# A change to a kernel

A Trainium2 kernel in raw Bass. Each change is traced through the code before it is run; then its result is given, and at the end why.

## The inputs

From the reference program:

~~~python
D_MODEL = 1024
BATCH = 1
SEQ = 512
DEPTH = 2
HEAD_DIM = 64
SB_HEADS = 4
MLA_HEADS = 4
RWKV_HEADS = 8
SB_WIDTH = SB_HEADS * HEAD_DIM
MLA_WIDTH = MLA_HEADS * HEAD_DIM
RWKV_WIDTH = RWKV_HEADS * HEAD_DIM
MIX_WIDTH = SB_WIDTH + MLA_WIDTH + RWKV_WIDTH
MLA_Q_LORA = 192
MLA_KV_LORA = 128
MLA_NOPE_DIM = 64
MLA_ROPE_DIM = 32
MLA_V_DIM = HEAD_DIM
ROPE_THETA = 10000.0
RWKV_DECAY_LORA = 64
RWKV_AAA_LORA = 64
RWKV_GATE_LORA = 128
RWKV_GN_EPS = 64e-5
SB_COLS = 3 * SB_WIDTH
MLA_COLS = MLA_Q_LORA + MLA_KV_LORA + MLA_ROPE_DIM
RWKV_COLS = 3 * RWKV_WIDTH + RWKV_DECAY_LORA + RWKV_AAA_LORA + RWKV_GATE_LORA
IN_COLS = SB_COLS + MLA_COLS + RWKV_COLS
D_FF = 2816
CONV_WIDTH = 3
Q_BLOCK = 128
LN_EPS = 1e-5
RMS_EPS = 1e-6
DEEPNORM_ALPHA = (2 * DEPTH) ** 0.25
DEEPNORM_BETA = (8 * DEPTH) ** -0.25
N_MIXERS = 2
N_LAYERS_A = (DEPTH + N_MIXERS - 1) // N_MIXERS
N_LAYERS_B = DEPTH // N_MIXERS
LRU_WIDTH = D_MODEL
LRU_HEADS = 4
CONV_WIDTH_2 = 4
LRU_C = 8.0
def setup_inputs(seed=0):
    out = dict(first_inputs(seed))
    for name, value in second_inputs(seed + 1).items():
        if name != "x":
            out[name + "_2"] = value
    return out
def setup_inputs(seed=0):
    import zlib
    import numpy as np
    out = dict(_drawn_inputs(seed))
    spreads = {}
    factors = {'mla_q_norm': 8.0,
     'mla_kv_norm': 8.0,
     'rwkv_w2': 8.0,
     'rwkv_a0': 7.211,
     'rwkv_k_k': 5.611,
     'rwkv_k_a': 4.78,
     'rwkv_gn_g': 8.0,
     'rwkv_gn_b': 8.0,
     'ffn_conv_b': 8.0,
     'norm_mix_g_2': 3.414,
     'lru_b_y_2': 8.0,
     'lru_b_in_2': 5.911,
     'lru_conv_b_2': 5.516,
     'lru_b_a_2': 8.0,
     'lru_b_x_2': 8.0,
     'lru_b_out_2': 22.199,
     'norm_ffn_g_2': 3.641,
     'pool_scale_2': 4.137}
    for name, (base, spread) in spreads.items():
        noise = np.random.default_rng([zlib.crc32(name.encode()), seed]).standard_normal(out[name].shape)
        drawn = base * np.exp(spread * noise) if base else spread * noise
        out[name] = __import__('jax').numpy.asarray(drawn.astype(out[name].dtype))
    for name, factor in factors.items():
        out[name] = (out[name] * factor).astype(out[name].dtype)
    return out
~~~

## The kernel

This version passes the check below. Parts that the changes do not touch are left out, as marked.

~~~python
from contextlib import ExitStack, contextmanager
import numpy as np
import concourse.bass as bass
from concourse import mybir
F32 = mybir.dt.float32
F32R = mybir.dt.float32r
BF16 = mybir.dt.bfloat16
I32 = mybir.dt.int32
ALU = mybir.AluOpType
ACT = mybir.ActivationFunctionType
AX_X = mybir.AxisListType.X
P = 128
S = 512
D = 1024
KT = D // P
CHUNK = KT * P
BLOCKS = S // P
DEPTH = 2
HD = 64
# ... lines 20 to 31 left out
C_MLA, C_SB, C_WAG = 0, 3, 9
C_UP, C_LORA = 11, 14
# ... lines 34 to 36 left out
C_WO = 26
C_FFN = []
# ... lines 39 to 50 left out
def uses_before(s, parity, special, both=()):
# ... lines 52 to 55 left out
    def __init__(self, pair0, use0, special, both=()):
        self.pair0, self.use0, self.special, self.both = pair0, use0, special, both
    def chunk(self, s, i=0):
        return self.pair0 * 2 + s + i * 2
    def landed(self, s, i=0):
        return (self.pair0 + s // 2 + i + 1) * 16
    def use(self, s, i=0):
        return self.bank(s, s % 2) + i
    def bank(self, s, parity):
        return self.use0[parity] + uses_before(s, parity, self.special, self.both)
def place1(layer):
    return Place(layer * (LC // 2), [layer * USES1[0], layer * USES1[1]], SPECIAL1,
                 BOTH1)
# ... lines 69 to 77 left out
    at, out = 0, {}
# ... lines 79 to 81 left out
    return out, at
# ... lines 83 to 89 stand in the diff
    c = np.zeros((P, NVC), np.float32)
    i, j = np.arange(P)[:, None], np.arange(P)[None, :]
    same = (i // HD) == (j // HD)
    def put(name, a, n=0):
        c[:, VC[name] + n:VC[name] + n + a.shape[1]] = a
    put("ident", (i == j))
    put("alpha", np.float32(ALPHA) * (i == j))
    put("neg_sb", np.where(j >= i, NEG, 0.0))
# ... lines 98 to 103 stand in the diff
    put("tri_incl", r <= t)
    put("upper_half", r < 32)
    put("lower_half", r >= 32)
# ... lines 107 to 124 left out
POOL_LOW = (1, 3, 5)
# ... lines 126 to 133 stand in the diff
def sums_before(k):
    return 2 + sum(SUMS[:k])
def sq_sums_before(k):
    return sum(SQ_SUMS[:k])
# ... lines 138 to 140 left out
def lows_before(k, turned=False):
    shared = len(POOL_LOW) * min(k, 3)
    return highs_before(k, turned) - shared
# ... lines 144 to 147 left out
def deferred_before(k):
    return sum(1 for d in DEFERRED if d < k)
# ... lines 150 to 154 left out
    def __init__(self, eng, sem, apart=None):
        self.eng, self.sem, self.base, self.n, self.apart = eng, sem, 0, 0, apart
# ... lines 157 to 159 left out
        wait = self.apart or type(self.eng).wait_ge
# ... lines 161 to 169 left out
def build(nc, x_in, stream, mod_stream, vecs1, vecs2, consts, bands, c_rows, out):
    ctx = ExitStack()
    with ctx:
# ... lines 173 to 175 left out
        def at(name, shape, offset, dt=F32):
            size = 4 * int(np.prod(shape[1:]))
            assert offset + size <= limit, (name, offset, size, limit)
            return nc.alloc_sbuf_tensor_at(name, shape, dt, offset=offset)
# ... lines 180 to 190 left out
        raw = sb("raw", [P, 2, CHUNK])
        wh = sb("wh", [P, 2, KT, P], F32R)
        wl = sb("wl", [P, 2, KT, P], F32R)
# ... lines 194 to 200 left out
        small = sb("small", [P, 16, 8])
        stat = sb("stat", [P, 4, 8])
        cc = sb("cc", [P, 4, 8])
        vcol = sb("vcol", [P, KT, 4], F32R)
        front_at = top[0]
        top[0] += 16384
        krv_at = top[0]
# ... lines 208 to 210 left out
        norm_sum = at("norm_sum", [P, S], krv_at)
        norm_sq = at("norm_sq", [P, S], krv_at + 2048)
        sq = at("sq", [P, 2, S], krv_at + 4096)
        nt = at("nt", [P, 2, S], krv_at + 12288)
        mean_t = at("mean_t", [P, S], krv_at + 8192)
# ... lines 216 to 221 stand in the diff
        r0 = top[0]
# ... lines 223 to 261 left out
        bl = rg("bl", [P, 2, 4, S])
# ... lines 263 to 279 left out
        lkT = rg("lkT", [P, 4, S])
# ... lines 281 to 289 left out
        pb = at("pb", [P, 2, 8, HD], decay_at)
# ... lines 291 to 297 left out
        hf = rg("hf", [P, 2, S])
        ua = rg("ua", [P, S + 4])
        cv = rg("cv", [P, S])
        gel = rg("gel", [P, S])
# ... lines 302 to 322 left out
        dbank = [ctx.enter_context(nc.psum_tensor(f"dense{i}", [P, S], F32)) for i in range(2)]
        aux = [ctx.enter_context(nc.psum_tensor(f"aux{i}", [P, S], F32)) for i in range(6)]
        def sem(name):
            return ctx.enter_context(nc.semaphore(name))
        def const(name, rows=slice(0, P), n=None, off=0):
            n = n if n is not None else dict(CONSTS)[name]
            return cst[rows, VC[name] + off:VC[name] + off + n]
        def vec(name, t, rows=slice(0, P)):
            return pv[rows, bass.ds(V1[name] + t, 1)]
# ... lines 332 to 338 left out
        hi_done = sem("hi_done")
        lo_done = sem("lo_done")
        pe_chunk = sem("pe_chunk")
        pe_half, hi_half, lo_half = sem("pe_half"), sem("hi_half"), sem("lo_half")
        bank_free = [sem("bank0_read"), sem("bank1_read")]
# ... lines 344 to 348 left out
        sq_ready, sums_tile, sums_pe = sem("sq_ready"), sem("sums_tile"), sem("sums_pe")
# ... lines 350 to 355 stand in the diff
        vtok_pe, vtok_ready = sem("vtok_pe"), sem("vtok_ready")
# ... lines 357 to 373 left out
        rkk_ready, bonus_pe, hats_ready = sem("rkk_ready"), sem("bonus_pe"), sem("hats_ready")
# ... lines 375 to 382 stand in the diff
        uw_pe, u_read0, u_read1 = sem("uw_pe"), sem("uw_read0"), sem("uw_read1")
# ... lines 384 to 386 left out
        wo_pe, sq_added = sem("wo_pe"), sem("sq_added")
# ... lines 388 to 397 left out
            sem("th_ready"), sem("a2_ready"), sem("m2_ready"), sem("m_ready"), sem("h_ready"))
# ... lines 399 to 405 stand in the diff
        NU = len(UNITS)
# ... lines 407 to 426 left out
        EXP_AT = range(16, 20)
# ... lines 428 to 434 stand in the diff
            pl = place1(k // 2)
            if k % 2:
                return bank_free[m % 2], pl.use(C_FFN[2][1] + m % 2, m // 2) + 1
            return bank_free[m % 2], pl.bank(C_WO + 5 + m // 2, m % 2)
# ... lines 439 to 505 left out
        def _(pe):
            def split_product(o, w, w_rows, k_rhs, first, last):
                (slot, cols), (h, l) = w, k_rhs
                a = wh[w_rows, slot].rearrange("p k m -> p (k m)")[:, cols:cols + P]
                b = wl[w_rows, slot].rearrange("p k m -> p (k m)")[:, cols:cols + P]
                pe.matmul(o, a, h, start=first, stop=False)
                pe.matmul(o, a, l, start=False, stop=False)
                return pe.matmul(o, b, h, start=False, stop=last)
# ... lines 514 to 548 left out
            def shared_low(tile_at, pool_at):
                def wait(k):
                    if k in POOL_LOW:
                        pe.wait_ge(xl_pool, pool_at + POOL_LOW.index(k) + 1)
                    else:
                        before = sum(1 for t in POOL_LOW if t < k)
                        pe.wait_ge(xl_ready, tile_at + k - before + 1)
                return wait
            def paired(pl, s, q, tile, order, h=xh, l=xl):
# ... lines 558 to 571 left out
                for j in range(2):
                    pe.wait_ge(lo_half, 2 * q + j + 1)
                    pe.wait_ge(bank_free[j], pl.use(s + j, 1))
                    for k in range(KT):
                        if k == 4:
                            pe.wait_ge(lo_done, pl.chunk(s + j, 1) + 1)
                        m = triple(s + j, k, h, l)
                    m.then_inc(pe_chunk, 1)
            def arriving(pl, s, q, count, tile, order=range(KT), h=xh, l=xl):
                paired(pl, s, q, tile, order, h, l)
                with pe.Fori(2, count // 2) as i:
# ... lines 583 to 590 stand in the diff
                    pe.wait_ge(sums_tile, sums_before(k) + 8)
                pe.matmul(aux[4 if square else 5][:], const("ones"),
                          norm_sq[:] if square else norm_sum[:], start=True, stop=True)\
                    .then_inc(sums_pe if square else mean_pe, 1)
# ... lines 595 to 603 stand in the diff
                        if half == 0:
                            pe.wait_ge(lo_done, pl.chunk(s + j) + 1)
# ... lines 606 to 633 stand in the diff
                                          (xh[:, t, :], xl[:, t, :]), t == 0, t == KT - 1)
                        if t == 3:
                            m.then_inc(pe_half, 1)
                        if t == KT - 1:
# ... lines 638 to 644 stand in the diff
                        m = triple(s + 2 + j, t)
# ... lines 646 to 652 stand in the diff
# ... lines 653 to 935 left out
            def inverses(L, pl):
# ... lines 937 to 963 left out
# ... lines 964 to 970 stand in the diff
# ... lines 971 to 997 left out
            def scan_chunks(L, b):
# ... lines 999 to 1005 stand in the diff
# ... lines 1006 to 1029 left out
                for p in range(4):
                    for e in range(2):
                        for c in range(2):
                            r, u = HALVES[c], uw[HALVES[c], s, 2 * p + e, 0, :]
# ... lines 1034 to 1040 stand in the diff
                            r = HALVES[c]
                            o = dbank[c][HALVES[e], p * HD:(p + 1) * HD]
                            m = pe.matmul(o, hats[r, 4, p, span(b, e)], lkT[r, p, span(b, e)],
# ... lines 1044 to 1079 left out
            for L in range(DEPTH):
                pl = place1(L)
                behind = 0
                if L == 0:
                    paired(pl, C_MLA, L * 2, in_turn(xl_ready, 0), range(KT))
# ... lines 1085 to 1091 stand in the diff
                for s in range(C_SB + 1 + behind, C_WAG + 1):
# ... lines 1093 to 1211 left out
            def pool_mix(g):
                pe.wait_ge(z_out, 4 * g + 4)
                for e in range(2):
# ... lines 1215 to 1218 left out
                    for s in range(BLOCKS):
                        z = z_tok[:, g, s, e * P:(e + 1) * P]
                        n = P if s == BLOCKS - 1 else P + 16
                        t = pe.matmul(o[:, s * P:s * P + n], z, band[:, 2 * g + (s == 0), 0:n],
                                      start=s == 0, stop=s == BLOCKS - 1, skip_group_check=True)
                    t.then_inc(pool_pe, 1)
# ... lines 1225 to 1231 stand in the diff
            norm_sums(6)
            pool_tokens(1)
            for j in range(2):
                pe.wait_ge(bank_free[j], pl.use(C_F1 + j))
# ... lines 1236 to 1238 left out
            pe.wait_ge(z_out, 4)
# ... lines 1240 to 1260 left out
        def _(act):
# ... lines 1262 to 1282 left out
            def rest(pl, s):
                slot = s % 2
                act.wait_ge(pe_chunk, pl.chunk(s) + 1)
                act.activation(wh[:, slot, 4:8].rearrange("p k m -> p (k m)"),
                               raw[:, slot, 4 * P:8 * P], ACT.Copy).then_inc(hi_done, 1)
            def square(k, m):
# ... lines 1289 to 1295 stand in the diff
                    act.wait_ge(sums_tile, sums_before(k) + m - 1)
                act.activation(sq[:, m % 2, :], x[:, m, :], ACT.Square).then_inc(sq_ready, 1)
            def squares(pl, k, s, m, i):
                act.wait_ge(bank_free[s % 2], pl.use(s, i) + 1)
                square(k, m)
            def norm_stats(k):
                act.wait_ge(var_ready, k + 1)
# ... lines 1303 to 1317 stand in the diff
                act.activation(vcol[:, :, 1], b, ACT.Copy).then_inc(vec_hi, 1)
            def ahead_hi(k, m, gain):
# ... lines 1320 to 1328 stand in the diff
                for m in range(KT):
                    act.wait_ge(n_mul, 8 * k + m + 1)
                    if k in IN_PLACE:
                        act.wait_ge(tile_used, 8 * in_place_before(k) + m + 1)
                    act.activation(xh[:, m, :], x[:, m, :], ACT.Identity, bias=vec(b, m))\
                        .then_inc(xh_ready, 1)
# ... lines 1335 to 1341 stand in the diff
                act.wait_ge(xl_ready, lows_before(k, True) + n + 1)
                act.activation(x[:, m, :], x[:, m, :], ACT.Identity, bias=vec(b, m))\
# ... lines 1344 to 1375 left out
            def projections(L, pl):
                behind = 2 if L and 1 in DEFERRED else 0
                if behind:
# ... lines 1379 to 1384 left out
                    for j in range(2):
                        rest(pl, C_MLA + 2 + j)
# ... lines 1387 to 1393 stand in the diff
                        shift_tile(1, n, "ln2_b")
                    act.wait_ge(vecs_ready, L + 1)
                else:
                    act.wait_ge(vecs_ready, L + 1)
                    early(pl, C_MLA, L * 2)
                    for j in range(2):
                        rest(pl, C_MLA + j)
                        act.activation(cq[:, j, :], dbank[j][:], ACT.Copy).then_inc(bank_free[j], 1)
# ... lines 1402 to 1608 left out
            def scan_chunks(L):
                act.wait_ge(inv_turned, L * 2 + 1)
                halves = XT[:].rearrange("q p (n t) -> q (p n) t", t=HD)
                act.activation(halves[:, :, 0:32], xT32[:], ACT.Copy,
                               scale=const("upper_half")).then_inc(xt_ready, 1)
                act.activation(halves[:, :, 32:64], xT32[:], ACT.Copy,
# ... lines 1615 to 1621 stand in the diff
                                   aux[2 + b % 2][:, 0:256].rearrange("q (h t) -> q h t", h=8),
                                   ACT.Copy, scale=const("lower_half")).then_inc(p_read, 1)
# ... lines 1624 to 1673 left out
            for L in range(DEPTH):
# ... lines 1675 to 1699 left out
                    turned_tiles(k, "ln1_b", pl, up, q)
# ... lines 1701 to 1705 left out
                for g, tiles in enumerate(GROUPS1):
                    up, down = C_FFN[g]
                    for i in range(tiles):
# ... lines 1709 to 1716 left out
                        else:
                            done(pl, up, i)
                        act.wait_ge(gel_ready, t)
# ... lines 1720 to 1726 stand in the diff
                        else:
                            src = TURNED[0] if early_chunks else dbank[0]
# ... lines 1729 to 1744 left out
                            shift_tile(k, i - 3, "ln1_b")
# ... lines 1746 to 1765 left out
            def modulated(k, bias, behind=None):
# ... lines 1767 to 1771 left out
                for m in range(KT):
                    act.wait_ge(n_mul, n0 + m + 1)
                    if behind is not None:
                        act.wait_ge(tile_used, 8 * in_place_before(k) + m + 1)
# ... lines 1776 to 1782 stand in the diff
# ... lines 1783 to 1785 left out
                act.activation(ua[:, 3:S + 3], dbank[j][:], ACT.Identity,
                               bias=vec2("b_in", m)).then_inc(bank_free[j], 1)
# ... lines 1788 to 1889 left out
            def ffn2(c0, q, k, lay, hid0, last):
# ... lines 1891 to 1902 left out
                def group(pg, h0, first, stats, end):
                    def up(i, j, src=dbank):
                        t = h0 + i * 2 + j
                        act.wait_ge(hf_ready, t)
# ... lines 1907 to 1913 stand in the diff
# ... lines 1914 to 1956 left out
# ... lines 1957 to 1963 stand in the diff
# ... lines 1964 to 1971 left out
        def _(dve):
            chain = Chain(dve, dve_chain)
            tt, stt, ts = dve.tensor_tensor, dve.scalar_tensor_tensor, dve.tensor_scalar
            MUL, ADD, SUB = ALU.mult, ALU.add, ALU.subtract
# ... lines 1976 to 1993 left out
            def rest(pl, s):
                slot = s % 2
                dve.wait_ge(hi_done, pl.chunk(s, 1) + 1)
                tt(wl[:, slot, 4:8].rearrange("p k m -> p (k m)"), raw[:, slot, 4 * P:8 * P],
                   wh[:, slot, 4:8].rearrange("p k m -> p (k m)").bitcast(F32), SUB)\
                    .then_inc(lo_done, 1)
            def refill(pl, s, i=0, more=True):
                if more:
                    prepare(pl.chunk(s, i) + 2, s % 2)
            def low(dst, src, hi, ready):
                tt(dst, src, hi.bitcast(F32), SUB).then_inc(ready, 1)
            def norm_scale(k, eps):
                dve.wait_ge(sums_pe, k + 1)
# ... lines 2007 to 2010 left out
# ... lines 2011 to 2017 stand in the diff
                else:
                    dve.wait_ge(sums_pe, k + 1)
# ... lines 2020 to 2029 stand in the diff
                    .then_inc(xl_ready, 1)
            def vec_split(g, b, value):
# ... lines 2032 to 2034 left out
                tt(vcol[:, :, 3], b, vcol[:, :, 1].bitcast(F32), SUB).then_inc(vec_ready, 1)
            def ahead_lo(k, m, gain):
                h, l = (xh, xl) if k in IN_PLACE else (hidh, hidl)
                dve.wait_ge(xh_ready, highs_before(k) + m + 1)
                stt(l[:, m, :], x[:, m, :], gain, h[:, m, :].bitcast(F32), MUL, SUB)\
# ... lines 2040 to 2059 stand in the diff
                elif m >= 6:
                    early_half(q + 1, m - 6)
            def turned_tiles(k, g, b, pl, s, q):
                early_half(q, 0)
                for m in range(3):
# ... lines 2065 to 2077 stand in the diff
                        centre(k, m + lead)
                    if m + 1 < KT:
                        scale(m + 1)
                    if m not in POOL_LOW:
                        dve.wait_ge(xh_ready, highs_before(k, True) + m + 1)
                        stt(xl[:, m, :], x[:, m, :], vec(b, m), xh[:, m, :].bitcast(F32), ADD, SUB)\
                            .then_inc(xl_ready, 1)
                    between(pl, s, q, m)
            def centred_tiles(k, g, b, high):
                lead = 3
                for m in range(lead):
                    centre(k, m)
                variance_tile(k)
                dve.wait_ge(rstd_ready, norms_scaled(k) + 1)
                def scale(m):
                    dve.wait_ge(centred_x, 8 * k + m + 1)
                    if m >= 2:
                        dve.wait_ge(n_aff, 8 * k + m - 1)
                        if high:
                            dve.wait_ge(xl_ready, lows_before(k) + m - 1
                                        - sum(1 for t in POOL_LOW if t < m - 1))
                    normal(m, vec(g, m), True)
                scale(0)
                for m in range(KT):
                    if m + lead < KT:
                        centre(k, m + lead)
                    if m + 1 < KT:
                        scale(m + 1)
                    if high and m not in POOL_LOW:
                        dve.wait_ge(xh_ready, highs_before(k) + m + 1)
                        shifted_low(m, vec(b, m))
# ... lines 2109 to 2342 left out
            def inverses(L):
# ... lines 2344 to 2350 stand in the diff
                    prod = outer[:, 0:n * w].rearrange("q (t j) -> q t j", j=w)
                    chain(tt(prod, mrow[:, k + 1:32, k:k + 1].to_broadcast([P, n, w]),
# ... lines 2353 to 2356 left out
                dve.transpose(xT32[:].rearrange("q n t -> q t n"), inv[:]).then_inc(inv_turned, 1)
# ... lines 2358 to 2465 left out
            for L in range(DEPTH):
# ... lines 2467 to 2475 left out
                ahead = k in DEFERRED
# ... lines 2477 to 2488 stand in the diff
                            dve.wait_ge(wo_pe, L * 8 + 4 + a + 1)
                        else:
# ... lines 2491 to 2514 stand in the diff
                        m = g * MODS + off + 2 * i + j - mod_late(L)
# ... lines 2516 to 2524 left out
                    for i in range(tiles):
# ... lines 2526 to 2548 left out
                        dve.wait_ge(pe_chunk, pl.chunk(up + 1, i) + 1)
                        dve.wait_ge(hidl_ready, t)
# ... lines 2551 to 2557 stand in the diff
                            tt(hf[:, 0, :], gel[:], src[:], MUL).then_inc(bank_free[1], 1)
# ... lines 2559 to 2780 left out
        def _(pool):
            chain = Chain(pool, pool_chain, wait_apart)
            for n, s in enumerate((mod_done, mod_done, sums_tile, sums_tile)):
                pool.memset(small[:, 14, n:n + 1], 0.0).then_inc(s, 1)
            pool.wait_ge(in_landed, 48)
            def clear_sums(k, ready, value, centred=False):
# ... lines 2787 to 2793 stand in the diff
                chain(pool.memset(norm_sq[:], 0.0))
            def low_parts(k):
                for n, m in enumerate(POOL_LOW):
# ... lines 2797 to 2802 stand in the diff
                        pool.wait_ge(*x_added(k, m))
# ... lines 2804 to 2811 stand in the diff
                    pool.wait_ge(sq_ready, 8 * k + m + 1)
                    pool.tensor_tensor(norm_sq[:], norm_sq[:], sq[:, m % 2, :], ALU.add)\
                        .then_inc(sq_added if k < 4 else sums_tile, 1)
            for L in range(DEPTH):
# ... lines 2816 to 2863 left out
# ... lines 2864 to 2871 stand in the diff
                for b in range(BLOCKS):
                    pool.wait_ge(prep_read, L * 36 + 8 + 2 * b + 2)
# ... lines 2874 to 2884 stand in the diff
# ... lines 2885 to 2975 left out
    at = 0
# ... lines 2977 to 3024 left out
~~~

## The check

Each version is built for the chip and then run in the instruction-level simulator with its race detector on. The run must end, and the outputs must be finite and agree with the reference within bounds. A version can fail by a data race, a semaphore race, a deadlock, NaN or inf, wrong values, a read of memory that it has not written, or a refusal by the build. The simulator fills memory that was never written with NaN and refuses most reads of bytes that still belong to an earlier tile.

## Change 1, to the kernel above

~~~diff
--- before.py
+++ after.py
@@ -83,7 +83,7 @@
 V1, NV1 = columns(LAYER_VECS)
 V2, NV2 = columns(VECS2)
 CONSTS = [("ident", 128), ("alpha", 128), ("neg_sb", 128), ("neg_mla", 128), ("heads", 128), ("ones", 128),
-          ("eye2", 64), ("tri", 64), ("tri_incl", 64), ("upper_half", 1),
+          ("fold", 2), ("eye2", 64), ("tri", 64), ("tri_incl", 64), ("upper_half", 1),
           ("lower_half", 1), ("rope", S), ("chunk_mask", S)]
 VC, NVC = columns(CONSTS)
 def constants():
@@ -98,6 +98,7 @@
     put("neg_mla", np.where(j > i, NEG, 0.0))
     put("heads", same)
     put("ones", np.ones((P, P)))
+    put("fold", i % 2 == j[:, 0:2])
     r, t = i % HD, np.arange(HD)[None, :]
     put("eye2", r == t)
     put("tri", r < t)
@@ -126,8 +127,8 @@
 DEFERRED = (0, 1, 2, 5)
 IN_PLACE = (1, 5)
 WIDE = (0, 1, 2, 3, 5)
-SUMS = (8, 8, 8, 8, 7, 8, 7, 0, 7)
-SQ_SUMS = (7, 8, 7, 8)
+SUMS = (0, 8, 0, 8, 7, 8, 7, 7, 7)
+SQ_SUMS = (14, 8, 14, 8)
 STAGE_NORM = (None, 0, 1, 2, 4, None, 5, 7)
 def norms_scaled(k):
     return k - (k > 6)
@@ -216,6 +217,7 @@
         rstd_t = at("rstd_t", [P, S], krv_at + 10240)
         var_t = at("var_t", [P, S], krv_at + 16384)
         ahead_t = at("ahead_t", [P, 2, S], krv_at + 18432)
+        rows_t = at("rows_t", [P, 2 * P], krv_at + 22528)
         wag_at = top[0]
         wag = sb("wag", [P, 2, S])
         st = at("st", [P, 4, 4, HD], wag_at)
@@ -350,6 +352,7 @@
         var_ready, sd_ready, stat_ready, rstd_ready = (sem("var_ready"), sem("sd_ready"),
                                                        sem("stat_ready"), sem("rstd_ready"))
         tile_used, ahead_ready = sem("tile_used"), sem("ahead_ready")
+        rows_read, cols_pe = sem("rows_read"), sem("cols_pe")
         mean_ready, mean_pe, centred_x = sem("mean_ready"), sem("mean_pe"), sem("centred_x")
         n_mul, n_aff, xl_pool = sem("n_mul"), sem("n_aff"), sem("xl_pool")
         shift_a = sem("shift_a")
@@ -375,8 +378,9 @@
         zero_ready, prep_pe, prep_read = sem("zero_ready"), sem("prep_pe"), sem("prep_read")
         diag_upper = sem("diag_upper")
         diag_copied = sem("diag_copied")
-        lb_masked, n_masked, lk_masked = sem("lb_masked"), sem("n_masked"), sem("lk_masked")
-        eye_ready, pb_zero, inv_turned = sem("eye_ready"), sem("pb_zero"), sem("inv_turned")
+        lbk_masked, n_masked = sem("lbk_masked"), sem("n_masked")
+        cleared, inv_turned = sem("cleared"), sem("inv_turned")
+        rstd_copied = sem("rstd_copied")
         rsum_ready = sem("rsum_ready")
         xt_ready, p_pe, p_read, q_pe, q_added = (sem("xt_ready"), sem("p_pe"), sem("p_read"),
                                                  sem("q_pe"), sem("q_added"))
@@ -399,7 +403,7 @@
         gx_ready, y_add = sem("gx_ready"), sem("y_add")
         band_landed, vec_hi, vec_ready = sem("band_landed"), sem("vec_hi"), sem("vec_ready")
         zshift_pe, zshift_ready = sem("zshift_pe"), sem("zshift_ready")
-        z_pe, z_out, pool_pe, sq_pe = sem("z_pe"), sem("z_out"), sem("pool_pe"), sem("sq_pe")
+        z_pe, z_out, pool_pe = sem("z_pe"), sem("z_out"), sem("pool_pe")
         out_tile, out_done = sem("out_tile"), sem("out_done")
         UNITS = [(kind, pair, i, e) for kind in ("sb", "mla") for pair in range(2)
                  for i in range(BLOCKS) for e in range(2)]
@@ -428,7 +432,8 @@
         OUT_AT = {30: 2, 31: 0}
         OUT_ORDER = (2, 0, 1, 3)
         MODS = 24
-        AHEAD, TURNED, COLS = (aux[0], aux[1]), (aux[3], aux[4]), aux[2]
+        AHEAD, TURNED, COLS = (aux[0], aux[1]), (aux[3], dbank[1]), aux[2]
+        MEAN, RSTD = aux[5], aux[4]
         def mod_late(L):
             return 4 if 2 * L in DEFERRED else 0
         def x_added(k, m):
@@ -583,8 +588,8 @@
                     for j in range(2):
                         dense(pl, s + j, i, h, l)
             def spread(k, square):
-                if k in (0, 2) and square:
-                    pe.wait_ge(sq_added, sq_sums_before(k) + 7)
+                if k in (0, 2):
+                    pe.wait_ge(sq_added, sq_sums_before(k) + (14 if square else 13))
                 elif k < 4 and square:
                     pe.wait_ge(sq_added, sq_sums_before(k) + 8)
                 else:
@@ -595,9 +600,6 @@
             def ahead_pair(pl, s, n, k):
                 h, l = (xh, xl) if k in IN_PLACE else (hidh, hidl)
                 low0, used0 = lows_before(k), 8 * in_place_before(k)
-                mine = slice(0, 4) if k < 4 else slice(1, 4, 2)
-                ours = slice(0, 2) if k < 4 else mine
-                n_hi = 4 if k < 4 else 2
                 pe.wait_ge(vec_ready, vecs_split(k))
                 for half in range(2):
                     for j in range(2):
@@ -606,28 +608,46 @@
                         for t in range(4 * half, 4 * half + 4):
                             if j == 0:
                                 pe.wait_ge(xl_ready, low0 + t + 1)
-                            split_product(AHEAD[j][:], ((s + j) % 2, t * P), slice(0, P),
-                                          (h[:, t, :], l[:, t, :]), t == 0, t == KT - 1)
-                            m = pe.matmul(COLS[:, 8 * j:8 * j + n_hi], wh[:, (s + j) % 2, t, :],
-                                          vcol[:, t, mine], start=t == 0 and j == 0, stop=False,
-                                          skip_group_check=True)
+                            m = split_product(AHEAD[j][:], ((s + j) % 2, t * P), slice(0, P),
+                                              (h[:, t, :], l[:, t, :]), t == 0, t == KT - 1)
                             if j == 1 and k in IN_PLACE:
                                 m.then_inc(tile_used, 1)
-                            m = pe.matmul(COLS[:, 8 * j:8 * j + 2], wl[:, (s + j) % 2, t, :],
-                                          vcol[:, t, ours], start=False, stop=t == KT - 1,
-                                          skip_group_check=True)
-                        m.then_inc(pe_half if half == 0 else pe_chunk, 1)
+                        if j == 0:
+                            m.then_inc(pe_half if half == 0 else pe_chunk, 1)
                         if half == 0 and j == 0 and k < 4:
                             spread(k, False)
+                    m = vector_rows(k, half)
+                    m.then_inc(pe_half if half == 0 else pe_chunk, 1)
                     if half == 0:
                         spread(k, True)
-            def turned_pair(pl, s, n, tile):
+            def vector_rows(k, half):
+                mine = slice(0, 4) if k < 4 else slice(1, 4, 2)
+                n = 4 if k < 4 else 2
+                for t in range(4 * half, 4 * half + 4):
+                    pe.matmul(COLS[0:n, 0:2 * P], vcol[:, t, mine], wh[:, :, t, :],
+                              start=t == 0, stop=False)
+                    m = pe.matmul(COLS[0:2, 0:2 * P], vcol[:, t, mine][:, 0:2], wl[:, :, t, :],
+                                  start=False, stop=t == KT - 1)
+                return m
+            def vector_columns(k):
+                pe.wait_ge(rows_read, deferred_before(k) + 1)
+                n, ones = (4, const("fold", slice(0, 4))) if k < 4 else \
+                    (2, const("ones", slice(0, 2), 2))
+                for j in range(2):
+                    m = pe.matmul(COLS[:, 256 + 2 * j:258 + 2 * j], rows_t[0:n, P * j:P * j + P],
+                                  ones, start=j == 0, stop=True, skip_group_check=True)
+                m.then_inc(cols_pe, 1)
+            def turned_pair(pl, s, n, k, tile):
                 q = halves(n)
                 for t in range(KT):
                     tile(t)
+                    if t == 3:
+                        vector_columns(k)
                     for j in range(2):
                         if t == 0:
                             pe.wait_ge(lo_half, 2 * q + j + 1)
+                            if j == 1:
+                                pe.wait_ge(bank_free[1], pl.use(s + 1) - 1)
                         if t == 4:
                             pe.wait_ge(lo_done, pl.chunk(s + j) + 1)
                         m = split_product(TURNED[j][:], ((s + j) % 2, t * P), slice(0, P),
@@ -638,7 +658,7 @@
                             m.then_inc(pe_chunk, 1)
                 for j in range(2):
                     pe.wait_ge(lo_half, 2 * (q + 1) + j + 1)
-                    pe.wait_ge(bank_free[j], pl.use(s + j, 1) - 2)
+                    pe.wait_ge(bank_free[j], pl.use(s + j, 1) - 2 + 2 * j)
                     for t in range(KT):
                         if t == 4:
                             pe.wait_ge(lo_done, pl.chunk(s + j, 1) + 1)
@@ -646,7 +666,7 @@
                     m.then_inc(pe_chunk, 1)
             def deferred(pl, s, n, k, count, tile):
                 ahead_pair(pl, s, n, k)
-                turned_pair(pl, s + 2, n, tile)
+                turned_pair(pl, s + 2, n, k, tile)
                 with pe.Fori(3, count // 2) as i:
                     for j in range(2):
                         dense(pl, s + j, i, xh, xl)
@@ -964,7 +984,7 @@
                 for _ in range(3):
                     pe.matmul(aux[0][:], const("ident"), cst[:, 0:S], start=True, stop=True)
                 pe.wait_ge(inv_turned, L * 2 + 2)
-                pe.wait_ge(pb_zero, L + 1)
+                pe.wait_ge(cleared, 2 * L + 2)
                 product(0)
                 mix_begin(L, pl, 5, 0)
                 product(1)
@@ -999,7 +1019,7 @@
                 k, s = L * 4 + b, b % 2
                 pe.wait_ge(u_read0, k + 1)
                 pe.wait_ge(u_read1, k + 1)
-                pe.wait_ge(lb_masked, k + 1)
+                pe.wait_ge(lbk_masked, 2 * k + 1)
                 pe.wait_ge(gz_read, k * 4)
                 for p in range(4):
                     for e in range(2):
@@ -1034,7 +1054,7 @@
                             o = dbank[c][HALVES[e], p * HD:(p + 1) * HD]
                             pe.matmul(o, u, bl[r, 1, p, span(b, e)], start=p == 0, stop=False,
                                       skip_group_check=True)
-                pe.wait_ge(lk_masked, k + 1)
+                pe.wait_ge(lbk_masked, 2 * k + 2)
                 for p in range(4):
                     for e in range(2):
                         for c in range(2):
@@ -1085,7 +1105,7 @@
                 elif 1 in DEFERRED:
                     behind = 2
                     ahead_pair(pl, C_MLA, L * 2, 1)
-                    turned_pair(pl, C_MLA + 2, L * 2, shared_low(lows_before(1, True), 3))
+                    turned_pair(pl, C_MLA + 2, L * 2, 1, shared_low(lows_before(1, True), 3))
                 else:
                     paired(pl, C_MLA, L * 2, shared_low(lows_before(1), 3), range(KT))
                 latent_sums(L)
@@ -1225,7 +1245,7 @@
             def pool_sums(m):
                 pe.wait_ge(sq_ready, 8 * 7 + m + 1)
                 add(1, sq[:, m % 2, :], m == 0, m == KT - 1)\
-                    .then_inc(sums_pe if m == KT - 1 else sq_pe, 1)
+                    .then_inc(sums_pe if m == KT - 1 else sums_tile, 1)
             pool_tokens(0)
             pe.wait_ge(vec_ready, vecs_split(4))
             pool_shift(0)
@@ -1289,7 +1309,7 @@
                 if m < 2:
                     act.wait_ge(sums_pe, k)
                 elif k in (0, 2):
-                    act.wait_ge(sq_added, sq_sums_before(k) + max(1, m - 2))
+                    act.wait_ge(sq_added, sq_sums_before(k) + max(2, 2 * m - 4))
                 elif k in (1, 3):
                     act.wait_ge(sq_added, sq_sums_before(k) + m - 1)
                 else:
@@ -1303,15 +1323,22 @@
                 act.activation(stat[:, 2, 0:4], stat[:, 2, 0:4], ACT.Sqrt).then_inc(sd_ready, 1)
             def mean_stats(k):
                 act.wait_ge(mean_pe, k + 1)
-                act.activation(mean_t[:], aux[5][:], ACT.Copy, scale=1.0 / D)\
+                act.activation(var_t[:], MEAN[:], ACT.Square, scale=1.0 / D)\
                     .then_inc(mean_ready, 1)
-                act.activation(var_t[:], aux[5][:], ACT.Square, scale=1.0 / D)\
-                    .then_inc(mean_ready, 1)
+                if k in DEFERRED:
+                    act.activation(mean_t[:], MEAN[:], ACT.Copy, scale=1.0 / D)\
+                        .then_inc(mean_ready, 1)
             def root_stats(k):
                 act.wait_ge(var_ready, k + 1)
                 act.activation(var_t[:], var_t[:], ACT.Ln).then_inc(sd_ready, 1)
                 act.wait_ge(sd_ready, k + 1)
-                act.activation(rstd_t[:], var_t[:], ACT.Exp, scale=-0.5).then_inc(rstd_ready, 1)
+                act.activation(RSTD[:], var_t[:], ACT.Exp, scale=-0.5).then_inc(rstd_ready, 1)
+                if k == 5:
+                    act.activation(rstd_t[:], var_t[:], ACT.Exp, scale=-0.5)\
+                        .then_inc(rstd_copied, 1)
+            def rows_out(k):
+                n = 4 if k < 4 else 2
+                act.activation(rows_t[0:n, :], COLS[0:n, 0:2 * P], ACT.Copy).then_inc(rows_read, 1)
             def vec_split(g, b):
                 if g is not None:
                     act.activation(vcol[:, :, 0], g, ACT.Copy, scale=-1.0)
@@ -1320,9 +1347,11 @@
                 dst = xh if k in IN_PLACE else hidh
                 act.activation(dst[:, m, :], x[:, m, :], ACT.Copy, scale=gain)\
                     .then_inc(xh_ready, 1)
-            def between(pl, s, q, m):
+            def between(pl, s, q, m, k):
                 if m in (0, 2):
                     rest(pl, s + m // 2)
+                    if m:
+                        rows_out(k)
                 elif m >= 6:
                     early_half(pl, s + 2, q + 1, m - 6)
             def turned_tiles(k, b, pl, s, q):
@@ -1335,7 +1364,7 @@
                     if m in POOL_LOW:
                         act.activation(x[:, m, :], x[:, m, :], ACT.Identity, bias=vec(b, m))\
                             .then_inc(n_aff, 1)
-                    between(pl, s, q, m)
+                    between(pl, s, q, m, k)
             OWN_LOW = tuple(m for m in range(KT) if m not in POOL_LOW)
             def shift_tile(k, n, b):
                 m = OWN_LOW[n]
@@ -1387,7 +1416,7 @@
                     for j in range(2):
                         act.wait_ge(ahead_ready, 2 * deferred_before(1) + j + 1)
                         act.activation(cq[:, j, :], ahead_t[:, j, :], ACT.Identity,
-                                       bias=small[:, 12, 4 * j + 1:4 * j + 2])\
+                                       bias=small[:, 12, 2 * j + 1:2 * j + 2])\
                             .then_inc(bank_free[j], 1)
                     act.activation(ckv[:], TURNED[0][:], ACT.Copy).then_inc(bank_free[0], 1)
                     for n in range(len(OWN_LOW)):
@@ -1615,7 +1644,7 @@
                                scale=const("lower_half")).then_inc(xt_ready, 1)
                 for b in range(BLOCKS):
                     act.wait_ge(p_pe, L * 4 + b + 1)
-                    act.wait_ge(pb_zero, L + 1)
+                    act.wait_ge(cleared, 2 * L + 2)
                     if b >= 2:
                         act.wait_ge(q_pe, L * 4 + b - 1)
                     act.activation(pb[:, b % 2, :, 0:32],
@@ -1720,7 +1749,7 @@
                         if early_chunks and i == 0:
                             act.wait_ge(ahead_ready, 2 * deferred_before(k) + 1)
                             act.activation(cv[:], ahead_t[:, 0, :], ACT.Identity,
-                                           scale=vec("conv2", 0), bias=small[:, 12, 2:3])
+                                           scale=vec("conv2", 0), bias=small[:, 12, 4:5])
                             act.wait_ge(conv_done, t)
                             act.activation(ua[:, 2:S + 2], ahead_t[:, 0, :], ACT.Identity,
                                            bias=small[:, 12, 1:2]).then_inc(bank_free[0], 1)
@@ -1776,7 +1805,7 @@
                     act.activation(xh[:, m, :], nt[:, m % 2, :], ACT.Identity,
                                    bias=bias(m)).then_inc(xh_ready, 1)
                     if behind is not None:
-                        between(*behind, m)
+                        between(*behind, m, k)
             act.wait_ge(fold_ready, 1)
             modulated(4, lambda m: mod[:, 0, m:m + 1])
             def conv_input(i, j):
@@ -1907,7 +1936,7 @@
                         if src is ahead_t:
                             act.wait_ge(ahead_ready, 2 * deferred_before(k) + j + 1)
                             act.activation(gel[:], ahead_t[:, j, :], ACT.Relu,
-                                           bias=small[:, 12, 4 * j + 1:4 * j + 2])\
+                                           bias=small[:, 12, 2 * j + 1:2 * j + 2])\
                                 .then_inc(bank_free[j], 1)
                         else:
                             act.activation(gel[:], src[j][:], ACT.Relu)\
@@ -1957,7 +1986,7 @@
             def pool_square(m):
                 act.wait_ge(y_add, 8 + m + 1)
                 if m >= 2:
-                    act.wait_ge(sq_pe, m - 1)
+                    act.wait_ge(sums_tile, sums_before(7) + m - 1)
                 act.activation(sq[:, m % 2, :], x[:, m, :], ACT.Square).then_inc(sq_ready, 1)
             pool_shift(0)
             norm_stats(6)
@@ -2011,7 +2040,7 @@
                 dve.reciprocal(inv, inv).then_inc(stat_ready, 1)
             def variance_tile(k):
                 if k < 4:
-                    dve.wait_ge(mean_ready, 2 * k + 2)
+                    dve.wait_ge(mean_ready, 2 * k + 1)
                     dve.wait_ge(sums_pe, k + 1)
                     chain(stt(var_t[:], aux[4][:], 1.0 / D, var_t[:], MUL, SUB))
                     ts(var_t[:], var_t[:], 0.0, LN_EPS, ALU.max, ADD).then_inc(var_ready, 1)
@@ -2020,10 +2049,10 @@
                     ts(var_t[:], aux[4][:], 1.0 / D, RMS_EPS, MUL, ADD).then_inc(var_ready, 1)
             def centre(k, m):
                 if m == 0:
-                    dve.wait_ge(mean_ready, 2 * k + 1)
-                tt(x[:, m, :], x[:, m, :], mean_t[:], SUB).then_inc(centred_x, 1)
+                    dve.wait_ge(mean_pe, k + 1)
+                stt(x[:, m, :], MEAN[:], -1.0 / D, x[:, m, :], MUL, ADD).then_inc(centred_x, 1)
             def normal(m, gain, wide):
-                stt(nt[:, m % 2, :], x[:, m, :], gain, rstd_t[:] if wide else aux[4][:], MUL, MUL)\
+                stt(nt[:, m % 2, :], x[:, m, :], gain, aux[4][:], MUL, MUL)\
                     .then_inc(n_mul, 1)
             def shifted_low(m, shift):
                 stt(xl[:, m, :], nt[:, m % 2, :], shift, xh[:, m, :].bitcast(F32), ADD, SUB)\
@@ -2040,20 +2069,21 @@
                     .then_inc(xl_ready, 1)
             def ahead_out(k, pl, s, j, also=None):
                 dve.wait_ge(pe_chunk, pl.chunk(s + j) + 1)
-                v = small[:, 12, 4 * j:4 * j + 4]
+                if j == 0:
+                    dve.wait_ge(cols_pe, deferred_before(k) + 1)
+                    chain(dve.tensor_copy(small[:, 12, 0:4], COLS[:, 256:260]))
+                    if also is not None:
+                        tt(small[:, 12, 4:5], small[:, 12, 1:2], also, MUL)
                 if k < 4:
-                    for n in range(2):
-                        t = column(v, n, 8 * j + n, 8 * j + 2 + n)
-                    chain(t)
-                    if also is not None:
-                        tt(v[:, 2:3], v[:, 1:2], also, MUL)
-                    chain(stt(ahead_t[:, j, :], mean_t[:], v[:, 0:1], AHEAD[j][:], MUL, ADD))
-                    tt(ahead_t[:, j, :], ahead_t[:, j, :], rstd_t[:], MUL).then_inc(ahead_ready, 1)
+                    if j == 0:
+                        dve.wait_ge(mean_ready, 2 * k + 2)
+                    chain(stt(ahead_t[:, j, :], mean_t[:], small[:, 12, 2 * j:2 * j + 1],
+                              AHEAD[j][:], MUL, ADD))
+                    tt(ahead_t[:, j, :], ahead_t[:, j, :], RSTD[:], MUL).then_inc(ahead_ready, 1)
                 else:
-                    column(v, 1, 8 * j, 8 * j + 1)
+                    if j == 0:
+                        dve.wait_ge(rstd_copied, 1)
                     tt(ahead_t[:, j, :], AHEAD[j][:], rstd_t[:], MUL).then_inc(ahead_ready, 1)
-            def column(v, n, a, b):
-                return ts(v[:, n:n + 1], COLS[:, a:a + 1], COLS[:, b:b + 1], None, ADD)
             def between(pl, s, q, m):
                 if m in (1, 3):
                     rest(pl, s + m // 2)
@@ -2065,13 +2095,13 @@
                     centre(k, m)
                 variance_tile(k)
                 early_half(q, 1)
-                lead = 5
+                lead = 6
                 for m in range(3, lead):
                     centre(k, m)
                 dve.wait_ge(rstd_ready, norms_scaled(k) + 1)
                 def scale(m):
                     dve.wait_ge(centred_x, 8 * k + m + 1)
-                    stt(x[:, m, :], x[:, m, :], vec(g, m), rstd_t[:], MUL, MUL).then_inc(n_mul, 1)
+                    stt(x[:, m, :], x[:, m, :], vec(g, m), RSTD[:], MUL, MUL).then_inc(n_mul, 1)
                 scale(0)
                 for m in range(KT):
                     if m + lead < KT:
@@ -2344,7 +2374,7 @@
                 flat = "q a b -> q (a b)"
                 dve.wait_ge(diag_copied, L * 4 + 4)
                 chain(dve.transpose(mrow[:].rearrange(flat), diag[:].rearrange(flat)))
-                dve.wait_ge(eye_ready, L + 1)
+                dve.wait_ge(cleared, 2 * L + 1)
                 chain(dve.tensor_copy(inv[:, 1:32, 0:1], mrow[:, 1:32, 0:1]))
                 for k in range(1, 31):
                     n, w = 31 - k, k + 1
@@ -2477,12 +2507,18 @@
                 if ahead:
                     vec_split(pv[:, V1["ln1_g"]:V1["ln1_g"] + 8],
                               pv[:, V1["ln1_b"]:V1["ln1_b"] + 8], vecs_split(k))
+                def tile_sum(m):
+                    if m > 1:
+                        dve.wait_ge(sq_added, sq_sums_before(k) + 2 * m - 3)
+                    dve.wait_ge(*x_added(k, m))
+                    tt(norm_sum[:] if m == KT - 1 else aux[3][:], x[:, m, :],
+                       x[:, 0, :] if m == 1 else aux[3][:], ADD).then_inc(sq_added, 1)
                 def square_sum(m):
                     dve.wait_ge(sq_ready, 8 * k + m + 1)
                     if m > 1:
-                        dve.wait_ge(sq_added, sq_sums_before(k) + m - 1)
-                    tt(norm_sq[:], sq[:, 0, :] if m == 1 else norm_sq[:], sq[:, m % 2, :], ADD)\
-                        .then_inc(sq_added, 1)
+                        dve.wait_ge(sq_added, sq_sums_before(k) + 2 * m - 2)
+                    tt(norm_sq[:] if m == KT - 1 else aux[4][:], sq[:, m % 2, :],
+                       sq[:, 0, :] if m == 1 else aux[4][:], ADD).then_inc(sq_added, 1)
                 for a in range(4):
                     for e in range(2):
                         if e == 0:
@@ -2491,24 +2527,19 @@
                             dve.wait_ge(pe_chunk, pl.chunk(C_WO + 4 + a) + 1)
                         m = 2 * a + e
                         tt(x[:, m, :], x[:, m, :], dbank[e][:], ADD).then_inc(bank_free[e], 1)
-                        if e and (ahead or a < 3):
-                            refill(pl, C_WO + 4 + a)
                         if m >= 2:
                             square_sum(m - 1)
-                        if ahead and m:
+                        if m:
+                            tile_sum(m)
                             ahead_lo(k, m - 1, vec("ln1_g", m - 1))
                 square_sum(KT - 1)
-                if ahead:
-                    up = C_FFN[0][0]
-                    ahead_lo(k, KT - 1, vec("ln1_g", KT - 1))
-                    turned_tiles(k, "ln1_g", "ln1_b", pl, up, q)
-                    ahead_out(k, pl, up, 0, vec("conv2", 0))
-                    for j in range(2):
-                        rest(pl, up + 2 + j)
-                    ahead_out(k, pl, up, 1)
-                else:
-                    refill(pl, C_WO + 7)
-                    centred_tiles(k, "ln1_g", "ln1_b", True)
+                up = C_FFN[0][0]
+                ahead_lo(k, KT - 1, vec("ln1_g", KT - 1))
+                turned_tiles(k, "ln1_g", "ln1_b", pl, up, q)
+                ahead_out(k, pl, up, 0, vec("conv2", 0))
+                for j in range(2):
+                    rest(pl, up + 2 + j)
+                ahead_out(k, pl, up, 1)
                 for g, tiles in enumerate(GROUPS1):
                     up, down = C_FFN[g]
                     def mod_product(off, i, j):
@@ -2551,7 +2582,7 @@
                         dve.wait_ge(gel_ready, t + 1)
                         if early_chunks and i == 0:
                             dve.wait_ge(ahead_ready, 2 * deferred_before(k) + 2)
-                            stt(hf[:, 0, :], ahead_t[:, 1, :], small[:, 12, 5:6], gel[:], ADD, MUL)\
+                            stt(hf[:, 0, :], ahead_t[:, 1, :], small[:, 12, 3:4], gel[:], ADD, MUL)\
                                 .then_inc(bank_free[1], 1)
                         else:
                             src = TURNED[1] if early_chunks else dbank[1]
@@ -2787,7 +2818,6 @@
                 pool.wait_ge(sums_pe, k)
                 wait_apart(pool, ready, value)
                 if k in (0, 2):
-                    chain(pool.memset(norm_sum[:], 0.0))
                     return
                 if centred:
                     pool.memset(norm_sum[:], 0.0)
@@ -2797,6 +2827,12 @@
                     pool.wait_ge(n_aff, 8 * k + (n if k in DEFERRED else m) + 1)
                     pool.tensor_tensor(xl[:, m, :], x[:, m, :], xh[:, m, :].bitcast(F32),
                                        ALU.subtract).then_inc(xl_pool, 1)
+            def low_weights(n, slot):
+                pool.wait_ge(hi_done, n + 1)
+                pool.wait_ge(lo_done, n)
+                pool.tensor_tensor(wl[:, slot].rearrange("p k m -> p (k m)"), raw[:, slot, :],
+                                   wh[:, slot].rearrange("p k m -> p (k m)").bitcast(F32),
+                                   ALU.subtract).then_inc(lo_done, 1)
             def sum_tiles(k):
                 for m in range(SUMS[k]):
                     if k < 4:
@@ -2804,8 +2840,6 @@
                         pool.wait_ge(sums_tile, sums_before(k) + m)
                         pool.tensor_tensor(norm_sum[:], norm_sum[:], x[:, m, :], ALU.add)\
                             .then_inc(sums_tile, 1)
-                        if k in (0, 2):
-                            continue
                         pool.wait_ge(sq_added, sq_sums_before(k) + m)
                     else:
                         pool.wait_ge(sums_tile, sums_before(k) + m)
@@ -2864,8 +2898,8 @@
                 wait_apart(pool, mixl_ready, L * 8 + 4)
                 chain(pool.memset(inv[:], 0.0))
                 pool.memset(inv[:].rearrange("q a b -> q (a b)")[:, 0:1024:33], 1.0)\
-                    .then_inc(eye_ready, 1)
-                pool.memset(pb[:], 0.0).then_inc(pb_zero, 1)
+                    .then_inc(cleared, 1)
+                pool.memset(pb[:], 0.0).then_inc(cleared, 1)
                 def masked(t, b, name, ready):
                     v = t[:, :, block_at(b)].rearrange("q p (n t) -> q p n t", n=2)
                     pool.tensor_tensor(v, v, mask(name), ALU.mult).then_inc(ready, 1)
@@ -2874,11 +2908,13 @@
                     masked(nT, b, "tri", n_masked)
                 wait_apart(pool, inv_turned, L * 2 + 1)
                 for b in range(BLOCKS):
-                    masked(bl[:, 1], b, "tri_incl", lb_masked)
-                    masked(lkT, b, "tri_incl", lk_masked)
+                    masked(bl[:, 1], b, "tri_incl", lbk_masked)
+                    masked(lkT, b, "tri_incl", lbk_masked)
                 clear_sums(L * 2, mixl_ready, L * 8 + 8, True)
                 pool.memset(ua[:, 0:3], 0.0).then_inc(ua_zero, 1)
-                sum_tiles(L * 2)
+                for a in range(4):
+                    n = place1(L).chunk(C_WO + 6 + a)
+                    low_weights(n, a % 2)
                 low_parts(L * 2)
                 clear_sums(L * 2 + 1, n_aff, L * 16 + 8, True)
                 sum_tiles(L * 2 + 1)
~~~

### Trace

1. Hunks in order.
- `CONSTS` and `constants`: a two-column `fold`.
- `SUMS`, `SQ_SUMS`: (0, 8, 0, 8, 7, 8, 7, 7, 7) and (14, 8, 14, 8).
- `rows_t`: 1024 bytes per partition at `krv_at + 22528`.
- Semaphores: adds `rows_read`, `cols_pe`, `lbk_masked`, `cleared`, `rstd_copied`; drops `sq_pe` and the split mask and zero semaphores.
- Banks: `TURNED` becomes aux[3] and dbank[1]; `MEAN` is aux[5], `RSTD` is aux[4].
- `spread`: waits `sq_added` at 13 or 14 for k 0 and 2.
- `ahead_pair`: the vector products leave the j loop for `vector_rows`; the increments of `pe_half` and `pe_chunk` are rearranged.
- `vector_columns`, `turned_pair`, `deferred`: a fold product, changed bank waits.
- Scan: merged mask and zero counts.
- `pool_sums`, `pool_square`: `sums_tile` in place of `sq_pe`.
- ACT: `square` thresholds, `mean_stats`, `root_stats`, `rows_out`, `between` with k, bias columns of small[:, 12].
- DVE: `variance_tile`, `centre`, `normal`, `ahead_out`, lead 6, `tile_sum`, `square_sum`, refills removed.
- Pool: no `norm_sum` clear for k 0 and 2, `low_weights`, masks, `sum_tiles` replaced.

2. Does `fold` pick the right rows? `i % 2 == j[:, 0:2]` broadcasts (128,1) with (1,2) to (128,2). Rows 0 to 3 are [1,0], [0,1], [1,0], [0,1]. The rows of COLS follow vcol columns 0 to 3: minus g high, b high, minus g low, b low. So column 0 sums rows 0 and 2 and column 1 sums rows 1 and 3. For k = 5, `ones` gives b twice. `small[:, 12, 0:4]` becomes g0, b0, g1, b1, and the readers at 2j, 2j+1 and 4 agree with it.

3. Is the space of `rows_t` clear of its neighbour? `ahead_t` starts at 18432 and is 2 x 512 x 4 = 4096 bytes, ending at 22528. `rows_t` starts exactly there. The extent of the region behind `krv_at` is left out.

4. Do the `sq_added` counts agree? The DVE loop runs `square_sum(m - 1)` and then `tile_sum(m)`. m=1: tile_sum(1) makes 1. m=2: square_sum(1) makes 2 and tile_sum(2) makes 3. m=4: 6 and 7. m=7: 12 and 13. The trailing square_sum(7) makes 14. `tile_sum(m)` waits 2m-3, the preceding tile sum. `square_sum(m)` waits 2m-2, the preceding square sum. ACT's `max(2, 2 * m - 4)` gives 2 for m=2 and m=3, after which sq[0] and sq[1] have been read, and 10 for m=7, which is square_sum(5). `spread` at 13 and 14 finds norm_sum and norm_sq written, since m=7 directs each to SBUF.

5. Does `sums_tile` fit the pool norm? sums_before(7) = 2 + 0+8+0+8+7+8+7 = 40. `pool_sums` adds 7, for m 0 to 6, matching `SUMS[7]`. `pool_square(2)` waits 41, the first sum. This agrees.

6. Are the new operands legal? `tile_sum`, `square_sum`, `centre`, `normal` and `scale` each take one PSUM tensor input. The Trainium skill's PSUM page allows VectorE at most one, so these stand. All the new PSUM writes are fp32.

7. `ahead_pair` now signals weights as free at j == 0. Is the slot really finished with? In the old lines, each j's high and low vector products read only slot (s+j)%2 and came before that j's `then_inc`. In the new lines:
`if j == 0: m.then_inc(pe_half if half == 0 else pe_chunk, 1)`
and only after both j's does `m = vector_rows(k, half)` run, which reads `wh[:, :, t, :]` and `wl[:, :, t, :]`, that is, both slots.
Take layer 0, k=0, s = up. With half 1, j=0: four tiles of split_product on slot up%2, then pe_chunk reaches chunk(up)+1. Next j=1 runs its twelve matmuls. Then `vector_rows(0, 1)` runs t = 4 to 7, reading wh and wl of both slots.

8. Who overwrites that slot on the early count? ACT's `turned_tiles` ends each turn with `between(pl, s, q, m, k)`, which at m=0 calls `rest(pl, s)`:
`act.wait_ge(pe_chunk, pl.chunk(s) + 1)` then `act.activation(wh[:, slot, 4:8] ...`.
The threshold is exactly the j=0 increment. The write covers tiles 4 to 7 of slot s%2, the bytes `vector_rows(k, 1)` has still to read. DVE's `rest` follows on hi_done and overwrites `wl[:, slot, 4:8]`, also still to be read.

9. Does some other wait hold ACT until the second chunk of the pair? At m=0 ACT needs the tile's n_mul, thus rstd_ready, var_ready and sums_pe. sums_pe comes from `spread(k, True)`, issued after half 0 and before half 1, so it says nothing about half 1. For k=0 the ahead operands are hidh and hidl, because IN_PLACE is (1, 5), so `tile_used` is not incremented and cannot order it. The wait on `chunk(s + 1) + 1` comes only at m=2. The printed waits leave the ACT write and the PE read unordered. The visible dependence of the ACT turned_tiles body on the norm stops at half 0.

10. Half 0 has the same shape: pe_half is raised by j=0 before `vector_rows(k, 0)` reads slot 0 tiles 0 to 3. The body of `early_half` that would consume it is left out, so this is only support for step 9.

11. Is the new `centre` safe on aux[5]? It waits `mean_pe` and reads `MEAN[:]` on DVE. ACT's `mean_stats` waits the same `mean_pe` and reads `MEAN[:]` once or twice. Neither waits on the other. The PSUM page states that ScalarE and VectorE reading one bank and quadrant at the same time collide, reads against reads included. Formerly `centre` waited `mean_ready` and read `mean_t` in SBUF. Whether the simulator reports two reads is not shown, but this points the same way.

12. Do the remaining counts hold? `cleared` rises twice per layer: 2L+1 after the eye, 2L+2 after pb. `lbk_masked` rises twice per block, so 2k+1 and 2k+2 are right. `rows_out` at m=2 follows `rest(pl, s + 1)`, whose wait is the pe_chunk raised by vector_rows, so COLS is complete there. `vector_columns` waits `rows_read`, ACT's copy. `low_weights` waits hi_done n+1 and lo_done n, which keeps its increments in chunk order. No cycle shows here.

13. Weighing. The arithmetic of the fold and the counts agree. The early pe_chunk for j == 0 frees a weight slot that `vector_rows(k, 1)` reads afterwards, and `rest` writes it on exactly that count. This is an unordered write and read of SBUF, reached in layer 0 at the first deferred norm. The unordered aux[5] reads come just before in time and belong to the same class. Stale or fresh weights could also give wrong values, but the detector should speak first. The forecast is a data race.

Verdict before the run: it fails with a data race (chance of passing: 10 in 100).

### Result

The version failed with a data race.

~~~text
PsumBankConflict: PSUM bank conflict (core 0): Activation READ(aux5) and the earlier DVE READ(aux5) both use PSUM bank 7, partitions 0-31, and nothing orders them: the earlier instruction is DVE instruction #372 and engine Activation is only synchronized with DVE instructions through #365.
Prior Instruction I-13360 : DVE TensorScalarPtr out=[dt.float32@x_50_set+1024:[[4096, 128], [1, 512]]] in=[dt.float32@aux5_set:[[512, 128], [1, 512]], -0.0009765625, dt.float32@x_50_set+1024:[[4096, 128], [1, 512]]] op0=AluOpType.mult reverse0=False op1=AluOpType.add reverse1=False apply_transpose=False is_tensor_scalar_addr=False is_scalar_tensor_tensor=True is_tensor_tensor_scan=False negate_second_output=False  update:S[centred_x]++1
Current Instruction I-9743 : ACT Activation wait:S[mean_pe]>=1 out=[dt.float32@var_t_73_set:[[512, 128], [1, 512]]] in=[dt.float32@aux5_set:[[512, 128], [1, 512]], 0, 0.0009765625, 0] func=ActivationFunctionType.Square  update:S[mean_ready]++1
~~~

## Trying a fix

Step 11 found this: DVE instruction #372, a `centre`, reads aux5 unordered with ACT's `Square` from `mean_stats`, both released by `mean_pe`. `centre` must wait for ACT's last `MEAN` read. Steps 7 to 10 found early slot releases; both signals must follow the `vector_rows` reads.

~~~diff
--- before.py
+++ after.py
@@ -613,21 +613,23 @@
                             if j == 1 and k in IN_PLACE:
                                 m.then_inc(tile_used, 1)
-                        if j == 0:
-                            m.then_inc(pe_half if half == 0 else pe_chunk, 1)
                         if half == 0 and j == 0 and k < 4:
                             spread(k, False)
-                    m = vector_rows(k, half)
-                    m.then_inc(pe_half if half == 0 else pe_chunk, 1)
+                    vector_rows(k, half, pe_half if half == 0 else pe_chunk)
                     if half == 0:
                         spread(k, True)
-            def vector_rows(k, half):
+            def vector_rows(k, half, done):
                 mine = slice(0, 4) if k < 4 else slice(1, 4, 2)
                 n = 4 if k < 4 else 2
                 for t in range(4 * half, 4 * half + 4):
                     pe.matmul(COLS[0:n, 0:2 * P], vcol[:, t, mine], wh[:, :, t, :],
-                              start=t == 0, stop=False)
-                    m = pe.matmul(COLS[0:2, 0:2 * P], vcol[:, t, mine][:, 0:2], wl[:, :, t, :],
-                                  start=False, stop=t == KT - 1)
-                return m
+                              start=t == 0, stop=False, skip_group_check=True)
+                    if t % 4 < 3:
+                        pe.matmul(COLS[0:2, 0:2 * P], vcol[:, t, mine][:, 0:2], wl[:, :, t, :],
+                                  start=False, stop=False, skip_group_check=True)
+                        continue
+                    for j in range(2):
+                        pe.matmul(COLS[0:2, P * j:P * j + P], vcol[:, t, mine][:, 0:2],
+                                  wl[:, j, t, :], start=False, stop=t == KT - 1,
+                                  skip_group_check=True).then_inc(done, 1)
             def vector_columns(k):
                 pe.wait_ge(rows_read, deferred_before(k) + 1)
@@ -2050,5 +2052,5 @@
             def centre(k, m):
                 if m == 0:
-                    dve.wait_ge(mean_pe, k + 1)
+                    dve.wait_ge(mean_ready, 2 * k + (2 if k in DEFERRED else 1))
                 stt(x[:, m, :], MEAN[:], -1.0 / D, x[:, m, :], MUL, ADD).then_inc(centred_x, 1)
             def normal(m, gain, wide):
~~~

`mean_ready` reaches 2k+2 after both ACT reads for k 0, 1 and 2, and 7 for k = 3, so `centre` follows them. The last low product of each half is split by slot, and each part raises one count after all reads of its slot; totals stay. The split restores the `skip_group_check` of the replaced products. Risks are a cycle through the later `pe_half` in left-out `early_half`, and a hidden bank reuse. Passing is somewhat likely. Chance of passing: 58 in 100.

The patched version passed the check.

The run confirms that the patched version passes; it was not run on a chip. Waiting for ACT's last `MEAN` read cures the reported conflict and gives up the overlap of the first `centre` calls with ACT's reads. No run tested the weight hunks alone. They move only the first count of each half later, behind the reads of its slot by `vector_rows`; the second count already came from the last product of `vector_rows` in change 1. The products in `vector_rows` now skip the group check, a need that no run showed. Mapping `wl[:, j]` to chunk s + j rests on an even s.

## Why change 1 failed

The rule that decides is the one of the Trainium skill's PSUM page: two engines that access one bank and quadrant at the same time collide, reads against reads included. One PE increment released both readers here. In the kernel before the change, `centre` read `mean_t` in SBUF after `mean_ready`, so ACT alone of the two read the bank. The page measured wrong data and an error status where such reads overlap, so on a chip this version could get both if the two reads overlapped (not run).

The trace in hindsight. The forecast of a data race was right, though step 13 rested it first on another cause: the weight slot that `vector_rows(k, 1)` reads after the early `pe_chunk`. Step 11 is the step that decides and holds; step 13 placed its pair earlier in time.

The result settles step 11's doubt: the checker does report two reads. The weight race of steps 7 to 9 is unconfirmed, because the first run stopped before it could show and the patched version mended both at once. From the printed lines it looks real. Step 10 leaned on the left-out `early_half`, and step 3 left the region's extent open.

To carry over. When an operand moves from an SBUF copy to the PSUM bank itself, list every other engine that reads or writes that bank in the same quadrants and check that its accesses are ordered with the new read, since two reads by ScalarE and VectorE already conflict.
